# A change to a kernel

A Trainium2 kernel in Tile for eight cores. Each change is traced through the code before it is run; then its result is given, and at the end why.

## The inputs

From the reference program:

~~~python
D_MODEL = 1024
BATCH = 1
SEQ = 512
DEPTH = 1
ATTN_HEADS = 8
HEAD_DIM = 64
ATTN_WIDTH = ATTN_HEADS * HEAD_DIM
LRU_WIDTH = D_MODEL - ATTN_WIDTH
LRU_BLOCKS = 8
LRU_BLOCK_DIM = LRU_WIDTH // LRU_BLOCKS
MIX_WIDTH = ATTN_WIDTH + LRU_WIDTH
IN_WIDTH = 4 * ATTN_WIDTH + 2 * LRU_WIDTH
MOBA_BLOCK = 256
MOBA_TOPK = 3
QUERY_CHUNK = 8
CONV_WIDTH = 4
LRU_C = 8.0
ROPE_THETA = 10000.0
EPS = 1e-6
kernel_name = "hymba_moba_rglru_block"
_drawn_inputs = setup_float32
def setup_float32(seed: int = 0) -> dict:
    key = jax.random.key(0)
    ks = jax.random.split(key, 20)
    f32 = jnp.float32
    nrm = lambda k, shape, s: jax.random.normal(k, shape, f32) * s
    u = jax.random.uniform(ks[13], (DEPTH, LRU_WIDTH), f32, 0.9, 0.999)
    a0 = u ** (1.0 / LRU_C)
    lru_lambda = jnp.log(a0) - jnp.log1p(-a0)
    return {
        "x": nrm(ks[0], (BATCH, SEQ, D_MODEL), 1.0),
        "c": nrm(ks[1], (BATCH, D_MODEL), 1.0),
        "w_mod": nrm(ks[2], (DEPTH, D_MODEL, 3 * D_MODEL), 0.5 * D_MODEL ** -0.5),
        "b_mod": nrm(ks[3], (DEPTH, 3 * D_MODEL), 0.01),
        "norm_gain": 1.0 + nrm(ks[4], (DEPTH, D_MODEL), 0.02),
        "w_in": nrm(ks[5], (DEPTH, D_MODEL, IN_WIDTH), D_MODEL ** -0.5),
        "conv_w": nrm(ks[6], (DEPTH, CONV_WIDTH, LRU_WIDTH), CONV_WIDTH ** -0.5),
        "conv_b": nrm(ks[7], (DEPTH, LRU_WIDTH), 0.01),
        "w_rgate": nrm(ks[8], (DEPTH, LRU_BLOCKS, LRU_BLOCK_DIM, LRU_BLOCK_DIM), LRU_BLOCK_DIM ** -0.5),
        "b_rgate": nrm(ks[9], (DEPTH, LRU_BLOCKS, LRU_BLOCK_DIM), 0.01),
        "w_igate": nrm(ks[10], (DEPTH, LRU_BLOCKS, LRU_BLOCK_DIM, LRU_BLOCK_DIM), LRU_BLOCK_DIM ** -0.5),
        "b_igate": nrm(ks[11], (DEPTH, LRU_BLOCKS, LRU_BLOCK_DIM), 0.01),
        "lru_lambda": lru_lambda,
        "attn_out_gain": 1.0 + nrm(ks[14], (DEPTH, ATTN_WIDTH), 0.02),
        "lru_out_gain": 1.0 + nrm(ks[15], (DEPTH, LRU_WIDTH), 0.02),
        "w_out": nrm(ks[16], (DEPTH, MIX_WIDTH, D_MODEL), MIX_WIDTH ** -0.5),
        "final_gain": 1.0 + nrm(ks[17], (D_MODEL,), 0.02),
    }
def setup_float32(seed=0):
    import zlib
    import numpy as np
    out = dict(_drawn_inputs(seed))
    spreads = {}
    factors = {'b_mod': 6.109,
     'norm_gain': 8.0,
     'conv_b': 8.0,
     'w_rgate': 2.699,
     'b_rgate': 64.0,
     'b_igate': 64.0,
     'attn_out_gain': 34.192,
     'lru_out_gain': 32.214,
     'final_gain': 8.583}
    for name, (base, spread) in spreads.items():
        noise = np.random.default_rng([zlib.crc32(name.encode()), seed]).standard_normal(out[name].shape)
        drawn = base * np.exp(spread * noise) if base else spread * noise
        out[name] = __import__('jax').numpy.asarray(drawn.astype(out[name].dtype))
    for name, factor in factors.items():
        out[name] = (out[name] * factor).astype(out[name].dtype)
    return out
def setup_inputs():
    return {k: jnp.asarray(v).astype(jnp.bfloat16) for k, v in setup_float32(0).items()}
~~~

## The kernel

This version passes the check below. Lines that stand in the diff are not repeated here, as marked.

~~~python
# ... lines 1 to 3 stand in the diff
B = mybir.dt.bfloat16
H = mybir.dt.float16
# ... lines 6 to 11 stand in the diff
    return {
        "conv_w": (None, None, ALL),
        "conv_b": (None, ALL),
        "w_rgate": (None, ALL, None, None),
        "b_rgate": (None, ALL, None),
        "w_igate": (None, ALL, None, None),
        "b_igate": (None, ALL, None),
        "lru_lambda": (None, ALL),
        "attn_out_gain": (None, ALL),
        "lru_out_gain": (None, ALL),
    }
# ... lines 23 to 84 stand in the diff
            sp.dma_start(out=xres[h * 64:(h + 1) * 64, :], in_=ins["x"][0, bass.ds(pid * 64, 64), h * 512:(h + 1) * 512])
            sp.dma_start(out=fgb[h * 64:(h + 1) * 64, :], in_=ins["final_gain"][None, h * 512:(h + 1) * 512].to_broadcast([64, 512]))
        wo = T("wo", [128, 8, 1024], B)
        for r in range(0, 8, 2):
            for h in range(2):
                sp.dma_start(
                    out=wo[h * 64:(h + 1) * 64, r:r + 2, :],
                    in_=ins["w_out"][0, h * 512 + r * 64:h * 512 + (r + 2) * 64, :].rearrange("(r p) c -> p r c", p=64),
                )
# ... lines 94 to 340 stand in the diff
        z1 = T("z1", [128, 512], F)
        z2 = T("z2", [128, 512], F)
# ... lines 343 to 355 stand in the diff
        with tc.collective(replica_groups=GROUPS, shared_outs=[big[:]], sems=1, stream="out") as cc:
            cc.remote_dma_broadcast_einops(big[:], o[:], remote_sem=cc.sems[0], repeat="R p f -> S p R f")
            cc.wait_inc(cc.sems[0], 16, acquire=[big[:]])
        ov = out[0].rearrange("(r t) (h c) -> h t r c", r=8, h=2)
        sp.dma_start(out=ov[0], in_=big[0:64])
        s.dma_start(out=ov[1], in_=big[64:128])
~~~

## The check

Each version is built for the chip and then run in the instruction-level simulator with its race detector on. The run must end, and the outputs must be finite and agree with the reference within bounds. A version can fail by a data race, a semaphore race, a deadlock, NaN or inf, wrong values, a read of memory that it has not written, or a refusal by the build. The simulator fills memory that was never written with NaN and refuses most reads of bytes that still belong to an earlier tile. Tile gives a tile its slot at its first write; tiles of one tag take their slots in the order in which the code first writes them, while other ready work may be reordered; a deadlock over slots is found when the kernel is built. The race detector takes semaphore waits and drains, with what follows from them, as order. Queue order serves between TensorE's matmuls and transposes, except in the row-tile case below; on another engine it does not order a compute instruction's write after an earlier compute instruction's read, whatever the distance. It also counts as data races, when nothing orders them, two engines on one PSUM bank and 32-partition quadrant, reads included; two matmuls from different row tiles of one tiling mode into one bank and quadrant; and two Pool instructions in which different Q7 cores both read or both write the same 16 partitions, the cores being counted from each operand's start partition. A wait on an engine's compute instruction covers its earlier compute instructions. Most reads of SBUF or PSUM bytes last written under another tensor's name are refused, padding included.

## Change 1, to the kernel above

~~~diff
--- before.py
+++ after.py
@@ -1,3 +1,4 @@
+import math
 import numpy as np
 from concourse import mybir, bass
 F = mybir.dt.float32
@@ -6,6 +7,7 @@
 A = mybir.AluOpType
 AF = mybir.ActivationFunctionType
 AX = mybir.AxisListType
+ET = mybir.EngineType
 ALL = ("core_a", "core_b", "hbm")
 GROUPS = [list(range(8))]
 def input_shard_spec():
@@ -23,62 +25,52 @@
 def rope_table():
     pos = np.arange(512, dtype=np.float32)
     inv = 10000.0 ** (-np.arange(0, 64, 2, dtype=np.float32) / 64)
-    ang = pos[:, None] * inv[None, :].astype(np.float32)
+    ang = (pos[:, None] * inv[None, :].astype(np.float32)).T
     c, s = np.cos(ang), np.sin(ang)
-    t = np.stack([np.concatenate([c, c], 1), np.concatenate([s, -s], 1)], 1)
-    return np.ascontiguousarray(t.reshape(4, 128, 2, 64).transpose(1, 0, 2, 3).reshape(128, 512)).astype(np.float16)
+    t = np.stack([np.concatenate([c, c, c, c]), np.concatenate([s, -s, s, -s])], 1)
+    return np.ascontiguousarray(t.reshape(128, 1024)).astype(np.float16)
 def kernel(tc, ins, outs):
     nc = tc.nc
     v, s, g, t, sp = nc.vector, nc.scalar, nc.gpsimd, nc.tensor, nc.sync
     out = outs[0]
-    pid = nc.partition_id()
     with (
         tc.sbuf_pool(name="sb", bufs=1) as pool,
-        tc.tile_pool(name="ps", bufs=2, space=bass.MemoryType.PSUM) as pp,
+        tc.tile_pool(name="ps", bufs=8, space=bass.MemoryType.PSUM) as pp,
+        tc.manual_schedule(engines={ET.PE, ET.Activation, ET.DVE, ET.Pool, ET.SP}),
     ):
         def T(name, shape, dt):
             return pool.tile(shape, dt, name=name)
-        def P(tag, shape, dt=F):
-            return pp.tile(shape, dt, name=tag, tag=tag)
-        sm = T("sm", [40, 128], B)
-        g.dma_start(out=sm[0:8, :], in_=ins["c"][0].rearrange("(k p) -> k p", p=128))
-        g.dma_start(out=sm[8:16, :], in_=ins["norm_gain"][0].rearrange("(k p) -> k p", p=128))
-        g.dma_start(out=sm[16:40, :], in_=ins["b_mod"][0].rearrange("(k p) -> k p", p=128))
+        def P(name, shape, dt=F):
+            return pp.tile(shape, dt, name=name, tag="b")
+        x = [T(f"x{j}", [128, 1024], B) for j in range(4)]
+        sm = T("sm", [32, 128], B)
+        prm = T("prm", [10, 64], B)
+        s.dma_start(out=sm[0:8, :], in_=ins["c"][0].rearrange("(k p) -> k p", p=128))
+        s.dma_start(out=prm[8:9, :], in_=ins["lru_lambda"][:, :])
+        for j in range(4):
+            sp.dma_start(out=x[j][:], in_=ins["x"][0, j * 128:(j + 1) * 128, :])
+        pid = sp.partition_id()
         wm = T("wm", [128, 8, 256], B)
         sp.dma_start(out=wm[:], in_=ins["w_mod"][0, :, bass.ds(pid * 256, 256)].rearrange("(k p) c -> p k c", p=128))
-        x = [T(f"x{j}", [128, 1024], B) for j in range(4)]
-        for j in range(4):
-            sp.dma_start(out=x[j][:], in_=ins["x"][0, j * 128:(j + 1) * 128, :])
-        wraw = {}
-        rope = T("rope", [128, 4, 2, 64], H)
+        wg1 = T("wxv", [128, 8, 2, 64], B)
+        wg2 = T("wqk", [128, 8, 2, 64], B)
+        wg3 = T("wzz", [128, 8, 2, 64], B)
+        rope = T("rope", [128, 2, 512], H)
         rt = nc.inline_tensor(rope_table())
-        for name, g0 in (("lz", 4), ("qk", 0), ("vz", 2)):
-            w = T("w" + name, [128, 8, 2, 64], B)
-            for i in range(2):
-                sp.dma_start(
-                    out=w[:, :, i, :],
-                    in_=ins["w_in"][0, :, bass.ds(pid * 64 + (g0 + i) * 512, 64)].rearrange("(k p) c -> p k c", p=128),
-                )
-            wraw[name] = w
-            if name == "lz":
-                sp.dma_start(out=rope[:].rearrange("p a b c -> p (a b c)"), in_=rt[:])
-        lp = T("lp", [128, 16], B)
-        wg = T("wg", [64, 2, 64], B)
-        s.dma_start(out=wg[:, 0, :], in_=ins["w_rgate"][0, 0])
-        s.dma_start(out=wg[:, 1, :], in_=ins["w_igate"][0, 0])
-        s.dma_start(out=lp[0:64, 0:4], in_=ins["conv_w"][0].rearrange("k c -> c k"))
-        s.dma_start(out=lp[0:64, 4:5], in_=ins["conv_b"].rearrange("a c -> c a"))
-        s.dma_start(out=lp[64:128, 4:5], in_=ins["conv_b"].rearrange("a c -> c a"))
-        s.dma_start(out=lp[0:64, 5:6], in_=ins["b_rgate"][0].rearrange("a c -> c a"))
-        s.dma_start(out=lp[64:128, 5:6], in_=ins["b_igate"][0].rearrange("a c -> c a"))
-        s.dma_start(out=lp[0:64, 6:7], in_=ins["lru_lambda"].rearrange("a c -> c a"))
-        s.dma_start(out=lp[0:64, 7:8], in_=ins["lru_out_gain"].rearrange("a c -> c a"))
-        agb = T("agb", [128, 64], B)
-        s.dma_start(out=agb[:], in_=ins["attn_out_gain"][:, :].to_broadcast([128, 64]))
         wmg = T("wmg", [128, 8, 128], B)
+        def wload(w, i, grp):
+            sp.dma_start(
+                out=w[:, :, i, :],
+                in_=ins["w_in"][0, :, bass.ds(pid * 64 + grp * 512, 64)].rearrange("(k p) c -> p k c", p=128),
+            )
+        wload(wg1, 0, 4)
+        wload(wg1, 1, 2)
+        wload(wg2, 0, 0)
+        wload(wg2, 1, 1)
+        sp.dma_start(out=rope[:].rearrange("p b c -> p (b c)"), in_=rt[:])
+        wload(wg3, 0, 3)
+        wload(wg3, 1, 5)
         sp.dma_start(out=wmg[:], in_=ins["w_mod"][0, :, bass.ds(pid * 128 + 2048, 128)].rearrange("(k p) c -> p k c", p=128))
-        bmg = T("bmg", [128, 128], B)
-        sp.dma_start(out=bmg[:], in_=ins["b_mod"][:, bass.ds(pid * 128 + 2048, 128)].to_broadcast([128, 128]))
         xres = T("xres", [128, 512], B)
         fgb = T("fgb", [128, 512], B)
         for h in range(2):
@@ -94,247 +86,344 @@
         ones = T("ones", [128, 128], B)
         ident = T("ident", [128, 128], B)
         identh = T("identh", [128, 128], H)
+        perm = T("perm", [128, 128], H)
         maskq = T("maskq", [128, 128], B)
         maskk = T("maskk", [128, 128], B)
         zer = T("zer", [128, 128], B)
         istk = T("istk", [128, 64], F)
         sel = T("sel", [128, 128], F)
         pair = T("pair", [128, 128], F)
-        onesf = T("onesf", [128, 128], F)
-        mhalf = T("mhalf", [128, 4], F)
+        eps = T("eps", [128, 1], F)
+        one1 = T("one1", [128, 1], F)
+        lnh = T("lnh", [128, 1], F)
+        NEG = -1.0e30
         v.memset(ones[:], 1.0)
         v.memset(zer[:], 0.0)
-        v.memset(onesf[:], 1.0)
-        v.memset(mhalf[:], -0.5)
-        NEG = -1.0e30
         g.affine_select(ident[:], ones[:], [[-1, 128]], A.is_equal, 0.0, base=0, channel_multiplier=1)
-        v.tensor_copy(identh[:], ident[:])
+        g.dma_start(out=sm[8:16, :], in_=ins["norm_gain"][0].rearrange("(k p) -> k p", p=128))
+        g.dma_start(out=sm[16:32, :], in_=ins["b_mod"][0, 0:2048].rearrange("(k p) -> k p", p=128))
+        bg = T("bg", [8, 128], B)
+        g.dma_start(out=bg[:], in_=ins["b_mod"][0, 2048:3072].rearrange("(k p) -> k p", p=128))
+        g.dma_start(out=prm[0:4, :], in_=ins["conv_w"][0])
+        g.dma_start(out=prm[4:5, :], in_=ins["conv_b"][:, :])
+        g.dma_start(out=prm[5:6, :], in_=ins["b_rgate"][0])
+        g.dma_start(out=prm[6:7, :], in_=ins["b_igate"][0])
+        g.dma_start(out=prm[7:8, :], in_=ins["attn_out_gain"][:, :])
+        g.dma_start(out=prm[9:10, :], in_=ins["lru_out_gain"][:, :])
+        wgb = T("wgb", [128, 2, 128], B)
+        v.memset(eps[:], 1e-6)
+        v.memset(one1[:], 1.0)
+        v.memset(lnh[:], math.log(0.5))
+        v.memset(wgb[:], 0.0)
+        for i, n in enumerate(("w_rgate", "w_igate")):
+            for h in range(2):
+                g.dma_start(out=wgb[h * 64:(h + 1) * 64, i, h * 64:(h + 1) * 64], in_=ins[n][0, 0])
         g.affine_select(maskq[:], zer[:], [[-1, 128]], A.is_ge, NEG, base=0, channel_multiplier=1)
         g.affine_select(maskk[:], zer[:], [[1, 128]], A.is_ge, NEG, base=0, channel_multiplier=-1)
-        v.tensor_tensor(istk[:], ident[:, 0:64], ident[:, 64:128], A.add)
-        v.memset(sel[:], 0.0)
-        v.memset(sel[0:64, 0:64], 1.0)
-        v.memset(sel[64:128, 64:128], 1.0)
-        v.tensor_copy(pair[:, 0:64], istk[:])
-        v.tensor_copy(pair[:, 64:128], istk[:])
-        smt_p = P("tp", [128, 40], B)
-        t.transpose(smt_p[:], sm[:], ident[0:40, 0:40])
-        smt = T("smt", [128, 40], F)
+        v.tensor_copy(identh[:], ident[:])
+        cT_p = P("cT", [128, 8], B)
+        t.transpose(cT_p[:], sm[0:8, :], ident[0:8, 0:8])
+        cf = T("cf", [128, 8], F)
+        v.tensor_copy(cf[:], cT_p[:])
+        cm = T("cm", [128, 8], F)
+        v.tensor_scalar(cm[:], cf[:], -80.0, None, A.max)
+        ce = T("ce", [128, 8], F)
+        s.activation(ce[:], cm[:], AF.Exp, scale=-1.0)
+        cd1 = T("cd1", [128, 8], F)
+        v.tensor_scalar(cd1[:], ce[:], 1.0, None, A.add)
+        cr = T("cr", [128, 8], F)
+        v.reciprocal(cr[:], cd1[:])
+        cact = T("cact", [128, 8], H)
+        v.tensor_tensor(cact[:], cf[:], cr[:], A.mult)
+        xT = T("xT", [128, 8, 512], H)
+        hT = T("hT", [128, 8, 512], H)
+        ssA = T("ssA", [128, 4], F)
+        ssB = T("ssB", [128, 4], F)
+        bB = T("bB", [128, 4], F)
+        lx = T("lx", [128, 4], F)
+        rstd = T("rstd", [128, 4], F)
+        junkA = T("junkA", [128, 512], B)
+        junkB = T("junkB", [128, 512], B)
+        tps = {}
+        def sq(j):
+            c = slice(j, j + 1)
+            s.activation(junkA[:], x[j][:, 0:512], AF.Square, accum_out=ssA[:, c])
+            v.scalar_tensor_tensor(junkB[:], x[j][:, 512:1024], 1.0, x[j][:, 512:1024], A.mult, A.mult, accum_out=ssB[:, c])
+            v.tensor_scalar(bB[:, c], ssB[:, c], 1.0 / 1024, 1e-6, A.mult, A.add)
+        def xt(j):
+            c = slice(j, j + 1)
+            s.activation(lx[:, c], ssA[:, c], AF.Ln, scale=1.0 / 1024, bias=bB[:, c])
+            s.activation(rstd[:, c], lx[:, c], AF.Exp, scale=-0.5)
+            dg = T(f"dg{j}", [128, 128], H)
+            v.tensor_scalar(dg[:], ident[:], rstd[:, c], None, A.mult)
+            for h in range(2):
+                tps[j, h] = P(f"xp{j}{h}", [128, 4, 128])
+                for k in range(4):
+                    kk = h * 4 + k
+                    t.matmul(tps[j, h][:, k, :], x[j][:, kk * 128:(kk + 1) * 128], dg[:], start=(k == 0), stop=(k == 3), skip_group_check=True)
+        def xe(j):
+            v.tensor_copy(xT[:, 0:4, j * 128:(j + 1) * 128], tps[j, 0][:])
+            s.copy(xT[:, 4:8, j * 128:(j + 1) * 128], tps[j, 1][:])
+        sq(0)
+        xt(0)
+        sq(1)
+        xe(0)
+        xt(1)
+        sq(2)
+        smt_p = P("smtp", [128, 32], B)
+        t.transpose(smt_p[:], sm[:], ident[0:32, 0:32])
+        smt = T("smt", [128, 32], F)
         v.tensor_copy(smt[:], smt_p[:])
-        cth = T("cth", [128, 8], F)
-        chalf = T("chalf", [128, 8], F)
-        cact = T("cact", [128, 8], H)
-        s.activation(cth[:], smt[:, 0:8], AF.Tanh, scale=0.5)
-        v.tensor_scalar(chalf[:], smt[:, 0:8], 0.5, None, A.mult)
-        v.scalar_tensor_tensor(cact[:], cth[:], 1.0, chalf[:], A.add, A.mult)
-        mod_p = P("mi", [128, 2])
+        pm_p = P("pmp", [128, 10])
+        for h in range(2):
+            t.matmul(pm_p[h * 64:(h + 1) * 64, :], prm[:], ident[0:10, 0:10], start=True, stop=True, skip_group_check=True)
+        pm = T("pm", [128, 10], F)
+        v.tensor_copy(pm[:], pm_p[:])
+        xe(1)
+        xt(2)
+        sq(3)
+        xe(2)
+        xt(3)
+        lam = pm[:, 8:9]
+        lab = T("lab", [128, 1], F)
+        lex = T("lex", [128, 1], F)
+        lln = T("lln", [128, 1], F)
+        lmx = T("lmx", [128, 1], F)
+        spl = T("spl", [128, 1], F)
+        c4 = T("c4", [128, 1], F)
+        c4n = T("c4n", [128, 1], F)
+        c8n = T("c8n", [128, 1], F)
+        v.scalar_tensor_tensor(lab[:], lam, -1.0, lam, A.mult, A.max)
+        s.activation(lex[:], lab[:], AF.Exp, scale=-1.0)
+        s.activation(lln[:], lex[:], AF.Ln, bias=one1[:])
+        v.tensor_scalar(lmx[:], lam, -1.0, 0.0, A.mult, A.max)
+        mod_p = P("modp", [128, 2])
         for m in range(2):
             for k in range(8):
-                t.matmul(mod_p[:, m:m + 1], wm[:, k, m * 128:(m + 1) * 128], cact[:, k:k + 1], start=(k == 0), stop=(k == 7))
+                t.matmul(mod_p[:, m:m + 1], wm[:, k, m * 128:(m + 1) * 128], cact[:, k:k + 1], start=(k == 0), stop=(k == 7), skip_group_check=True)
         mod = T("mod", [128, 2], F)
         v.tensor_copy(mod[:], mod_p[:])
         modx = T("modx", [128, 8, 2], F)
         with tc.collective(replica_groups=GROUPS, shared_outs=[modx[:]], sems=1, stream="mod") as cc:
-            inc = cc.remote_dma_broadcast_einops(modx[:], mod[:], remote_sem=cc.sems[0], repeat="R p f -> S p R f")
+            cc.remote_dma_broadcast_einops(modx[:], mod[:], remote_sem=cc.sems[0], repeat="R p f -> S p R f")
             cc.wait_inc(cc.sems[0], 16, acquire=[modx[:]])
+        xe(3)
+        v.tensor_tensor(spl[:], lln[:], lmx[:], A.add)
+        v.tensor_scalar(c4[:], spl[:], 4.0, None, A.mult)
+        v.tensor_scalar(c4n[:], spl[:], -4.0, None, A.mult)
+        v.tensor_scalar(c8n[:], spl[:], -8.0, None, A.mult)
+        hb = T("hb", [128, 2], F)
+        v.tensor_scalar(hb[:], pm[:, 5:7], 0.5, None, A.mult)
+        ag5 = T("ag5", [128, 1], F)
+        lg5 = T("lg5", [128, 1], F)
+        v.tensor_scalar(ag5[:], pm[:, 7:8], 0.5, None, A.mult)
+        v.tensor_scalar(lg5[:], pm[:, 9:10], 0.5, None, A.mult)
+        cd = T("cd", [64, 4, 64], B)
+        for k in range(4):
+            v.tensor_scalar(cd[:, k, :], ident[0:64, 0:64], pm[0:64, k:k + 1], None, A.mult)
         mm = T("mm", [128, 16], F)
         v.tensor_tensor(mm[:], modx[:].rearrange("p r f -> p (r f)"), smt[:, 16:32], A.add)
-        shb = T("shb", [128, 8], B)
         G = T("G", [128, 8], F)
         v.scalar_tensor_tensor(G[:], mm[:, 8:16], 1.0, smt[:, 8:16], A.add, A.mult)
-        v.tensor_copy(shb[:], mm[:, 0:8])
-        xT = [T(f"xT{j}", [128, 8, 128], B) for j in range(4)]
-        ssx = T("ssx", [128, 4], F)
-        junk = T("junk", [128, 1024], B)
+        for k in range(8):
+            if k in (3, 7):
+                s.activation(hT[:, k, :], xT[:, k, :], AF.Identity, scale=G[:, k:k + 1], bias=mm[:, k:k + 1])
+            else:
+                v.tensor_scalar(hT[:, k, :], xT[:, k, :], G[:, k:k + 1], mm[:, k:k + 1], A.mult, A.add)
+        def proj(name, w, ks=range(8), p=None):
+            p = p or P(name, [128, 512])
+            wf = w[:].rearrange("p k a b -> p k (a b)")
+            for k in ks:
+                t.matmul(p[:], wf[:, k, :], hT[:, k, :], start=(k == 0), stop=(k == 7))
+            return p
+        xv = proj("xv", wg1)
+        xl = T("xl", [64, 515], B)
+        v.memset(xl[:, 0:3], 0.0)
+        s.copy(xl[:, 3:515], xv[0:64, :])
+        vT = T("vT", [64, 512], B)
+        s.copy(vT[:], xv[64:128, :])
+        pv = perm[:].rearrange("p (a b c) -> p a b c", a=2, b=2)
+        iv = ident[:].rearrange("p (a b c) -> p a b c", a=2, b=2)
+        for b in range(2):
+            v.tensor_copy(pv[:, :, b, :], iv[:, :, 1 - b, :])
+        qk = proj("qk", wg2, range(0, 4))
+        cp = P("cp", [128, 256])
+        for k in range(4):
+            for h in range(2):
+                t.matmul(cp[h * 64:(h + 1) * 64, :], cd[:, k, :], xl[:, k + 256 * h:k + 256 * h + 256], start=(k == 0), stop=(k == 3), skip_group_check=True)
+        proj("qk", wg2, range(4, 8), qk)
+        xc = T("xc", [128, 256], B)
+        s.activation(xc[:], cp[:], AF.Identity, bias=pm[:, 4:5])
+        gp = P("gp", [128, 2, 256])
+        for i in range(2):
+            t.matmul(gp[:, i, :], wgb[:, i, :], xc[:], start=(i == 0), stop=(i == 1), skip_group_check=True)
+        mA = T("mA", [128, 512], H)
+        mB = T("mB", [128, 512], H)
+        v.tensor_tensor(mA[:], qk[:], rope[:, 0, :], A.mult)
+        v.tensor_tensor(mB[:], qk[:], rope[:, 1, :], A.mult)
+        th = T("th", [128, 2, 256], F)
+        s.activation(th[:, 0, :], gp[:, 0, :], AF.Tanh, scale=0.5, bias=hb[:, 0:1])
+        s.activation(th[:, 1, :], gp[:, 1, :], AF.Tanh, scale=0.5, bias=hb[:, 1:2])
+        aa = T("aa", [128, 256], F)
+        a2 = T("a2", [128, 256], F)
+        tt = T("tt", [128, 256], F)
+        s.activation(tt[:], th[:, 0, :], AF.Tanh, scale=c4[:], bias=c4[:])
+        s.activation(a2[:], th[:, 0, :], AF.Exp, scale=c8n[:], bias=c8n[:])
+        zz = proj("zz", wg3, range(0, 4))
+        qkr = P("qkr", [128, 512])
+        t.matmul(qkr[:], identh[:], mA[:], start=True, stop=False)
+        t.matmul(qkr[:], perm[:], mB[:], start=False, stop=True)
+        qT = T("qT", [64, 512], H)
+        kT = T("kT", [64, 512], H)
+        s.copy(qT[:], qkr[0:64, :])
+        v.tensor_copy(kT[:], qkr[64:128, :])
+        proj("zz", wg3, range(4, 8), zz)
+        gx = T("gx", [128, 256], B)
+        ww = T("ww", [128, 256], F)
+        v.scalar_tensor_tensor(gx[:], th[:, 1, :], 1.0, xc[:], A.add, A.mult)
+        v.scalar_tensor_tensor(ww[:], a2[:], 1.0, tt[:], A.add, A.mult)
+        s.activation(aa[:], th[:, 0, :], AF.Exp, scale=c4n[:], bias=c4n[:])
+        thz = T("thz", [128, 512], F)
+        sz = T("sz", [128, 512], B)
+        s.activation(thz[:], zz[:], AF.Tanh, scale=0.5)
+        lw = T("lw", [128, 256], F)
+        nn = T("nn", [128, 256], B)
+        s.activation(lw[:], ww[:], AF.Ln)
+        s.activation(nn[:], lw[:], AF.Exp, scale=0.5, bias=lnh[:])
+        vt_p = P("vtp", [128, 4, 64], B)
         for j in range(4):
-            tp = P("tp", [128, 8, 128], B)
-            for k in range(8):
-                t.transpose(tp[:, k, :], x[j][:, k * 128:(k + 1) * 128], ident[:])
-            if j % 2 == 0:
-                v.tensor_copy(xT[j][:], tp[:])
-            else:
-                s.copy(xT[j][:], tp[:])
-            s.activation(junk[:], x[j][:], AF.Square, accum_out=ssx[:, j:j + 1])
-        msx = T("msx", [128, 4], F)
-        rstd = T("rstd", [128, 4], F)
-        v.tensor_scalar(msx[:], ssx[:], 1.0 / 1024, 1e-6, A.mult, A.add)
-        g.tensor_tensor(rstd[:], msx[:], mhalf[:], A.pow)
-        vz = T("vz", [128, 4, 129], B)
-        v.memset(vz[:, :, 0:1], 1.0)
-        lz = T("lz", [128, 4, 128], B)
-        qkf = T("qkf", [128, 4, 128], F)
-        qkT = T("qkT", [64, 2, 512], H)
-        dst = {"lz": lambda j: lz[:, j, :], "qk": lambda j: qkf[:, j, :], "vz": lambda j: vz[:, j, 1:129]}
-        for name in ("lz", "qk", "vz"):
-            w = wraw[name][:].rearrange("p k a b -> p k (a b)")
-            ws = T("ws" + name, [128, 8, 128], H)
-            for k in range(8):
-                v.tensor_scalar(ws[:, k, :], w[:, k, :], G[:, k:k + 1], None, A.mult)
-            bp = P("mi", [128, 128])
-            for k in range(8):
-                t.matmul(bp[:], shb[:, k:k + 1].to_broadcast([128, 128]), w[:, k, :], start=(k == 0), stop=(k == 7))
-            bb = T("bb" + name, [128, 128], F)
-            s.copy(bb[:], bp[:])
-            for j in range(4):
-                pj = P("pj", [128, 128])
-                for k in range(8):
-                    t.matmul(pj[:], xT[j][:, k, :], ws[:, k, :], start=(k == 0), stop=(k == 7))
-                v.scalar_tensor_tensor(dst[name](j), pj[:], rstd[:, j:j + 1], bb[:], A.mult, A.add)
-                if name == "qk":
-                    e = g if j < 2 else v
-                    m = T(f"rm{j}", [128, 2, 2, 64], F)
-                    qr = T(f"qr{j}", [128, 2, 64], H)
-                    e.tensor_tensor(
-                        m[:],
-                        qkf[:, j, :].rearrange("p (a c) -> p a c", a=2)[:, None, :, :].to_broadcast([128, 2, 2, 64]),
-                        rope[:, j, :, None, :].to_broadcast([128, 2, 2, 64]),
-                        A.mult,
-                    )
-                    e.tensor_tensor(qr[:, :, 0:32], m[:, 0, :, 0:32], m[:, 1, :, 32:64], A.add)
-                    e.tensor_tensor(qr[:, :, 32:64], m[:, 0, :, 32:64], m[:, 1, :, 0:32], A.add)
-                    tp = P("tp", [64, 2, 128], H)
-                    for i in range(2):
-                        t.transpose(tp[:, i, :], qr[:, i, :], identh[:])
-                    s.copy(qkT[:, :, j * 128:(j + 1) * 128], tp[:])
-            if name == "lz":
-                spl = T("spl", [64, 1], F)
-                c4 = T("c4", [64, 1], F)
-                c4n = T("c4n", [64, 1], F)
-                s.activation(spl[:], lp[0:64, 6:7], AF.Softplus, scale=-1.0)
-                v.tensor_scalar(c4[:], spl[:], 4.0, None, A.mult)
-                v.tensor_scalar(c4n[:], spl[:], -4.0, None, A.mult)
-                lpf = T("lpf", [128, 8], F)
-                v.tensor_copy(lpf[0:64, :], lp[0:64, 0:8])
-                v.tensor_copy(lpf[64:128, 4:6], lp[64:128, 4:6])
-                hb = T("hb", [128, 1], F)
-                v.tensor_scalar(hb[:], lpf[:, 5:6], 0.5, None, A.mult)
-                g5 = T("g5", [64, 1], F)
-                v.tensor_scalar(g5[:], lpf[0:64, 7:8], 0.5, None, A.mult)
-                cd = T("cd", [64, 4, 128], B)
-                for k in range(4):
-                    for h in range(2):
-                        v.tensor_scalar(cd[:, k, h * 64:(h + 1) * 64], ident[0:64, 0:64], lpf[0:64, k:k + 1], None, A.mult)
-                lzT = P("tp", [128, 512], B)
-                for j in range(4):
-                    t.transpose(lzT[:, j * 128:(j + 1) * 128], lz[:, j, :], ident[:])
-                xl = T("xl", [64, 515], B)
-                v.memset(xl[:, 0:3], 0.0)
-                s.copy(xl[:, 3:515], lzT[0:64, :])
-                thz = T("thz", [128, 512], F)
-                szl = T("szl", [64, 512], B)
-                s.activation(thz[64:128, :], lzT[64:128, :], AF.Tanh, scale=0.5)
-                v.scalar_tensor_tensor(szl[:], thz[64:128, :], 1.0, lzT[64:128, :], A.add, A.mult)
-                cp = P("mi", [128, 512])
-                for k in range(4):
-                    t.matmul(cp[:], cd[:, k, :], xl[:, k:k + 512], start=(k == 0), stop=(k == 3))
-                xc = T("xc", [128, 512], B)
-                s.activation(xc[:], cp[:], AF.Identity, bias=lpf[:, 4:5])
-                gp = P("mi", [128, 512])
-                t.matmul(gp[:], wg[:].rearrange("p a b -> p (a b)"), xc[0:64, :], start=True, stop=True)
-                th = T("th", [128, 512], F)
-                s.activation(th[:], gp[:], AF.Tanh, scale=0.5, bias=hb[:])
-                aa = T("aa", [64, 512], F)
-                s.activation(aa[:], th[0:64, :], AF.Exp, scale=c4n[:], bias=c4n[:])
-                tt = T("tt", [64, 512], F)
-                s.activation(tt[:], th[0:64, :], AF.Tanh, scale=c4[:], bias=c4[:])
-                a2 = T("a2", [64, 512], F)
-                g.tensor_tensor(a2[:], aa[:], aa[:], A.mult)
-                gx = T("gx", [64, 512], B)
-                v.scalar_tensor_tensor(gx[:], th[64:128, :], 1.0, xc[64:128, :], A.add, A.mult)
-                ww = T("ww", [64, 512], F)
-                v.scalar_tensor_tensor(ww[:], a2[:], 1.0, tt[:], A.add, A.mult)
-                nn = T("nn", [64, 512], B)
-                s.activation(nn[:], ww[:], AF.Sqrt, scale=0.25)
-                u = T("u", [64, 512], B)
-                v.tensor_tensor(u[:], nn[:], gx[:], A.mult)
-                hh = T("hh", [64, 512], F)
-                v.tensor_tensor_scan(hh[:], aa[:], u[:], 0.0, A.mult, A.add)
-                mixf = T("mixf", [128, 8, 33], F)
-                mix = mixf[:].bitcast(B)
-                v.scalar_tensor_tensor(
-                    mix[64:128, :, 0:64],
-                    hh[:].rearrange("p (a b) -> p a b", a=8), g5[:], szl[:].rearrange("p (a b) -> p a b", a=8), A.mult, A.mult)
-                hsq = T("hsq", [64, 512], B)
-                s.activation(hsq[:], hh[:], AF.Square)
-                ssl = P("mi", [128, 4])
-                for j in range(4):
-                    t.matmul(ssl[:, j:j + 1], hsq[:, j * 128:(j + 1) * 128], ones[0:64, 0:1], start=True, stop=True)
-                mixs = mixf[:].rearrange("p (j e) c -> p j e c", e=2)[:, :, :, 32]
-                for e in range(2):
-                    v.tensor_copy(mixs[64:128, :, e], ssl[e * 64:(e + 1) * 64, :])
-        ag5 = T("ag5", [128, 64], F)
-        v.tensor_scalar(ag5[:], agb[:], 0.5, None, A.mult)
-        ssa = T("ssa", [128, 4], F)
-        for j in range(4):
+            t.transpose(vt_p[:, j, :], vT[:, j * 128:(j + 1) * 128], ident[0:64, 0:64])
+        v1 = T("v1", [128, 4, 128], B)
+        g.memset(v1[:, :, 64:128], 1.0)
+        v.tensor_copy(v1[:, :, 0:64], vt_p[:])
+        Ss, STs, PTs, Ds = {}, {}, {}, {}
+        def smm(j):
             n = (j + 1) * 128
-            S = P("s", [128, n])
-            t.matmul(S[:], qkT[:, 0, j * 128:n], qkT[:, 1, 0:n], start=True, stop=False)
+            S = Ss[j] = P(f"S{j}", [128, n])
+            t.matmul(S[:], qT[:, j * 128:n], kT[:, 0:n], start=True, stop=False)
             t.matmul(S[:, j * 128:n], ident[:], maskq[:], start=False, stop=True)
+        def dmx(j):
             mx = T(f"mx{j}", [128, 1], F)
-            v.reduce_max(mx[:], S[:], AX.X)
-            D = T(f"D{j}", [128, 128], B)
-            v.tensor_scalar(D[:], ident[:], mx[:], -1.0, A.mult, A.mult)
-            ST = P("s", [128, j + 1, 128])
+            v.reduce_max(mx[:], Ss[j][:], AX.X)
+            Ds[j] = T(f"D{j}", [128, 128], B)
+            v.tensor_scalar(Ds[j][:], ident[:], mx[:], -1.0, A.mult, A.mult)
+        def stmm(j):
+            n = (j + 1) * 128
+            ST = STs[j] = P(f"ST{j}", [128, j + 1, 128])
             for i in range(j + 1):
-                t.matmul(ST[:, i, :], qkT[:, 1, i * 128:(i + 1) * 128], qkT[:, 0, j * 128:n], start=(i == 0), stop=False, skip_group_check=True)
+                t.matmul(ST[:, i, :], kT[:, i * 128:(i + 1) * 128], qT[:, j * 128:n], start=(i == 0), stop=False, skip_group_check=True)
             t.matmul(ST[:, j, :], ident[:], maskk[:], start=False, stop=False, skip_group_check=True)
-            t.matmul(ST[:], ones[:], D[:, None, :].to_broadcast([128, j + 1, 128]), start=False, stop=True, skip_group_check=True)
-            PT = T(f"PT{j}", [128, j + 1, 128], B)
-            s.activation(PT[:], ST[:], AF.Exp, scale=0.125)
-            zt = T(f"zt{j}", [128, 64], F)
-            zg = T(f"zg{j}", [128, 64], F)
-            sz = T(f"sz{j}", [128, 64], F)
-            s.activation(zt[:], vz[:, j, 65:129], AF.Tanh, scale=0.5)
-            g.tensor_tensor(zg[:], vz[:, j, 65:129], ag5[:], A.mult)
-            v.scalar_tensor_tensor(sz[:], zt[:], 1.0, zg[:], A.add, A.mult)
-            O = P("pj", [128, 65])
+        def stm(j):
+            t.matmul(STs[j][:], ones[:], Ds[j][:, None, :].to_broadcast([128, j + 1, 128]), start=False, stop=True, skip_group_check=True)
+        def ex(j):
+            PTs[j] = T(f"PT{j}", [128, j + 1, 128], B)
+            s.activation(PTs[j][:], STs[j][:], AF.Exp, scale=0.125)
+        OT = P("OT", [128, 512])
+        def omm(j):
             for i in range(j + 1):
-                t.matmul(O[:], PT[:, i, :], vz[:, i, 0:65], start=(i == 0), stop=(i == j))
-            rl = T(f"rl{j}", [128, 1], F)
-            v.reciprocal(rl[:], O[:, 0:1])
-            aj = T(f"aj{j}", [128, 64], B)
-            v.scalar_tensor_tensor(aj[:], O[:, 1:65], rl[:], sz[:], A.mult, A.mult)
-            oj = T(f"oj{j}", [128, 64], B)
-            s.activation(oj[:], O[:, 1:65], AF.Square, scale=rl[:], accum_out=ssa[:, j:j + 1])
-            aT = P("tp", [64, 128], B)
-            t.transpose(aT[:], aj[:], ident[:])
-            v.tensor_copy(mix[0:64, 2 * j:2 * j + 2, 0:64], aT[:].rearrange("p (a b) -> p a b", a=2))
-        for e in range(2):
-            v.tensor_copy(mixs[0:64, :, e], ssa[e * 64:(e + 1) * 64, :])
-        gp2 = P("mi", [128, 128])
-        for k in range(8):
-            t.matmul(gp2[:], cact[:, k:k + 1].to_broadcast([128, 128]), wmg[:, k, :], start=(k == 0), stop=(k == 7))
-        gs = T("gs", [128, 128], B)
-        v.tensor_tensor(gs[:], gp2[:], bmg[:], A.add)
-        gx8 = T("gx8", [128, 8, 128], B)
-        with tc.collective(replica_groups=GROUPS, shared_outs=[gx8[:]], sems=1, stream="gate") as cc:
-            cc.remote_dma_broadcast_einops(gx8[:], gs[:], remote_sem=cc.sems[0], repeat="R p f -> S p R f")
-            cc.wait_inc(cc.sems[0], 16, acquire=[gx8[:]])
-        gbc = T("gbc", [128, 512], B)
-        for h in range(2):
-            g.tensor_copy(gbc[h * 64:(h + 1) * 64, :].rearrange("p (r c) -> p r c", r=4), gx8[h * 64:(h + 1) * 64, h * 4:h * 4 + 4, :])
+                t.matmul(OT[:, j * 128:(j + 1) * 128], v1[:, i, :], PTs[j][:, i, :], start=(i == 0), stop=(i == j), skip_group_check=True)
+        mixf = T("mixf", [128, 8, 33], F)
+        mix = mixf[:].bitcast(B)
+        rec = T("rec", [64, 512], F)
+        at = T("at", [64, 512], F)
+        sqm = T("sqm", [128, 512], B)
+        ssp = P("ssp", [128, 8])
+        u = T("u", [128, 256], B)
+        hh = T("hh", [128, 512], F)
+        def fin(e):
+            c = slice(e * 256, e * 256 + 256)
+            v.reciprocal(rec[:, c], OT[64:128, c])
+            v.tensor_tensor(at[:, c], OT[0:64, c], rec[:, c], A.mult)
+            s.activation(sqm[0:64, c], at[:, c], AF.Square)
+            v.scalar_tensor_tensor(mix[0:64, e * 4:e * 4 + 4, 0:64], at[:, c].rearrange("p (a b) -> p a b", a=4), ag5[0:64, :],
+                                   sz[0:64, c].rearrange("p (a b) -> p a b", a=4), A.mult, A.mult)
+            for d in range(e * 4, e * 4 + 4):
+                t.matmul(ssp[0:64, d:d + 1], sqm[0:64, d * 64:(d + 1) * 64], ones[0:64, 0:1], start=True, stop=True, skip_group_check=True)
+        def scan(e):
+            c = slice(e * 256, e * 256 + 256)
+            p = slice(e * 64, e * 64 + 64)
+            v.tensor_tensor_scan(hh[64:128, c], aa[p, :], u[p, :], 0.0 if e == 0 else hh[64:128, 255:256], A.mult, A.add)
+        smm(3)
+        smm(2)
+        stmm(3)
+        dmx(3)
+        stm(3)
+        v.tensor_tensor(u[:], nn[:], gx[:], A.mult)
+        dmx(2)
+        ex(3)
+        stmm(2)
+        stm(2)
+        smm(1)
+        smm(0)
+        scan(0)
+        dmx(1)
+        omm(3)
+        ex(2)
+        stmm(1)
+        stm(1)
+        dmx(0)
+        ex(1)
+        omm(2)
+        stmm(0)
+        stm(0)
+        ex(0)
+        scan(1)
+        omm(1)
+        v.scalar_tensor_tensor(sz[:], thz[:], 1.0, zz[:], A.add, A.mult)
+        fin(1)
+        omm(0)
+        s.activation(sqm[64:128, :], hh[64:128, :], AF.Square)
+        v.scalar_tensor_tensor(mix[64:128, :, 0:64], hh[64:128, :].rearrange("p (a b) -> p a b", a=8), lg5[64:128, :],
+                               sz[64:128, :].rearrange("p (a b) -> p a b", a=8), A.mult, A.mult)
+        for d in range(8):
+            t.matmul(ssp[64:128, d:d + 1], sqm[64:128, d * 64:(d + 1) * 64], ones[64:128, 0:1], start=True, stop=True, skip_group_check=True)
+        fin(0)
+        v.tensor_copy(mixf[:, :, 32], ssp[:])
         mrf = T("mrf", [128, 8, 33], F)
         mr = mrf[:].bitcast(B)
         with tc.collective(replica_groups=GROUPS, shared_outs=[mrf[:]], sems=1, stream="mix") as cc:
             cc.remote_dma_broadcast_einops(mrf[:], mixf[:], remote_sem=cc.sems[0], rearrange="R p S f -> S p R f")
             cc.wait_inc(cc.sems[0], 16, acquire=[mrf[:]])
+        gt_p = P("gtp", [128, 1])
+        for k in range(8):
+            t.matmul(gt_p[:], wmg[:, k, :], cact[:, k:k + 1], start=(k == 0), stop=(k == 7))
+        gsb = T("gsb", [128, 1], F)
+        v.tensor_copy(gsb[:], gt_p[:])
+        gx8 = T("gx8", [128, 8, 1], F)
+        with tc.collective(replica_groups=GROUPS, shared_outs=[gx8[:]], sems=1, stream="gate") as cc:
+            cc.remote_dma_broadcast_einops(gx8[:], gsb[:], remote_sem=cc.sems[0], repeat="R p f -> S p R f")
+            cc.wait_inc(cc.sems[0], 16, acquire=[gx8[:]])
+        bgT_p = P("bgT", [128, 8], B)
+        t.transpose(bgT_p[:], bg[:], ident[0:8, 0:8])
+        gcol = T("gcol", [128, 8], H)
+        v.tensor_tensor(gcol[:], gx8[:, :, 0], bgT_p[:], A.add)
+        gb_p = P("gbp", [128, 4, 128])
+        for q in range(4):
+            for h in range(2):
+                t.matmul(gb_p[h * 64:(h + 1) * 64, q, :], gcol[:, h * 4 + q:h * 4 + q + 1].to_broadcast([128, 64]), identh[:], start=(q == 0), stop=(q == 3), skip_group_check=True)
+        gbc = T("gbc", [128, 512], H)
+        s.copy(gbc[:].rearrange("p (a b) -> p a b", a=4), gb_p[:])
+        g.tensor_tensor(istk[:], ident[:, 0:64], ident[:, 64:128], A.add)
+        g.memset(sel[:], 0.0)
+        g.memset(sel[0:64, 0:64], 1.0)
+        g.memset(sel[64:128, 64:128], 1.0)
+        g.tensor_copy(pair[:, 0:64], istk[:])
+        g.tensor_copy(pair[:, 64:128], istk[:])
         st = T("st", [128, 1], F)
         v.tensor_reduce(st[:], mrf[:, :, 32], AX.X, A.add)
         rs = T("rs", [128, 1], F)
         rs2 = T("rs2", [128, 1], F)
-        eps = T("eps", [128, 1], F)
-        v.memset(eps[:], 1e-6)
-        s.activation(rs[:], st[:], AF.Sqrt, scale=1.0 / 512, bias=eps[:])
-        v.reciprocal(rs2[:], rs[:])
+        s.activation(rs[:], st[:], AF.Ln, scale=1.0 / 512, bias=eps[:])
+        s.activation(rs2[:], rs[:], AF.Exp, scale=-0.5)
         D2 = T("D2", [128, 64], F)
         v.tensor_scalar(D2[:], istk[:], rs2[:], None, A.mult)
-        bcp = P("mi", [128, 64])
+        bcp = P("bcp", [128, 64])
         t.matmul(bcp[:], sel[:], D2[:], start=True, stop=True)
         bc = T("bc", [128, 64], B)
         v.tensor_copy(bc[:], bcp[:])
         ms = T("ms", [128, 8, 64], B)
         v.tensor_tensor(ms[:], mr[:, :, 0:64], bc[:, None, :].to_broadcast([128, 8, 64]), A.mult)
-        Y = P("s", [128, 512])
+        Y = P("Y", [128, 512])
         for r in range(8):
             for h in range(2):
                 t.matmul(Y[h * 64:(h + 1) * 64, :], ms[:, r, :], wo[:, r, h * 512:(h + 1) * 512], start=(r == 0), stop=(r == 7), skip_group_check=True)
@@ -343,13 +432,13 @@
         v.tensor_tensor(z1[:], Y[:], gbc[:], A.mult)
         v.tensor_tensor(z2[:], z1[:], xres[:], A.add)
         fss = T("fss", [128, 1], F)
-        s.activation(junk[:, 0:512], z2[:], AF.Square, accum_out=fss[:])
-        fp = P("mi", [128, 1])
+        s.activation(junkA[:], z2[:], AF.Square, accum_out=fss[:])
+        fp = P("fp", [128, 1])
         t.matmul(fp[:], pair[:], fss[:], start=True, stop=True)
         fr = T("fr", [128, 1], F)
         fr2 = T("fr2", [128, 1], F)
-        s.activation(fr[:], fp[:], AF.Sqrt, scale=1.0 / 1024, bias=eps[:])
-        v.reciprocal(fr2[:], fr[:])
+        s.activation(fr[:], fp[:], AF.Ln, scale=1.0 / 1024, bias=eps[:])
+        s.activation(fr2[:], fr[:], AF.Exp, scale=-0.5)
         o = T("o", [128, 512], B)
         v.scalar_tensor_tensor(o[:], z2[:], fr2[:], fgb[:], A.mult, A.mult)
         big = T("big", [128, 8, 512], B)
~~~

### Trace

1. The hunks in order.
- Header: adds `math`, `ET`, and the rope table turned to [128, 2, 512].
- Pools: PSUM goes to one tag `b` with 8 slots. `manual_schedule` is added, and `pid` exists only on `sp`.
- Loads: `sm` becomes [32,128], with new `prm` [10,64], `bg` and `wgb`; weights regrouped as `wg1`, `wg2`, `wg3`.
- Front: `c` silu by Exp, row norms by Ln/Exp, transposes by matmul with `dg`, and modulation applied into `hT`.
- Projections come out transposed. The LRU is folded on 128 partitions as two token halves; `Sqrt` becomes `Ln` plus `Exp`.
- Attention: `OT` [128,512] with a ones block in `v1`; sums in `ssp`.
- Tail: gate column through `gcol`; `istk`, `sel` and `pair` built on Pool; the final roots by Ln/Exp.

2. Does any engine but `sp` use `pid`? The printed uses are `wm`, `wload`, `wmg` and the `x` rows of `xres`, all `sp.dma_start`. None is left on another engine.

3. Rows of `sm`: c at 0:8, gain at 8:16, `b_mod[0, 0:2048]` at 16:32, so 32 rows are filled and `ident[0:32, 0:32]` fits. The early `cT` transpose reads only rows 0:8. `prm` rows: 0:4, 4, 5, 6, 7, 8, 9, all ten written. `pm` columns follow: 4 conv bias, 5:7 gate biases, 7 attention gain, 8 lambda, 9 LRU gain. `wgb` is zeroed whole before the four diagonal DMAs.

4. PSUM slots, counted in program order. `cT`, then `xp00` and `xp01`, freed by `xe(0)`; `xp10` and `xp11` come later, with `smtp` and `pmp` before `xe(1)`: four live. Middle: `zz` lives from `proj("zz"...)` to `sz`. At `smm(2)`, `zz`, S3, S2 are live; `stmm(3)` makes four; `dmx(3)`, `dmx(2)`, `ex(3)` free three. Then ST2, S1, S0 and `OT` make five with `zz`. Last: `zz` goes at `sz`, before `ssp` is first written. With slots drawn from the free ones the count stays below 8 and every release precedes the need in the text. No cycle appears.

5. Accumulation bits. `xp`: `start=(k == 0)` clears the bank once; k = 1..3 write other columns with clear bits, so they overwrite. `gp`, `gb_p` and `ST` follow the same idiom. In `cp` and `pm_p` the halves lie in quadrants 0-1 and 2-3, and each has its own start; the Trainium skill's PSUM page makes the zero region bank times quadrants written. `OT`: omm(3) ends before omm(2) starts, and so on to omm(0); a start clears bits, not data. `qk` and `zz` are split around other matmuls, but those go to other banks.

6. Row tiles in `ssp`: `sqm[0:64]` writes partitions 0:64, `sqm[64:128]` writes 64:128. The quadrants differ, so the row-tile rule is not met.

7. Values of the front. `x[j]` block transposed times `dg` gives feature by token, scaled by rstd. `hT = xT*G + shift` for all eight k (3 and 7 on ScalarE). Groups 4, 2 | 0, 1 | 3, 5 match xl, v, q, k, attention z, LRU z. The convolution reads `xl[:, k+256h : k+256h+256]`: for h=1, k=3 it is 259:515, the end exactly. `xl[:, 0:3]` is zeroed.

8. The scan. Half 0 uses `aa[0:64]`, half 1 `aa[64:128]`, with the start value `hh[64:128, 255:256]` written by half 0. SBUF inputs share a start partition in each call, and the order is scan(0), scan(1).

9. Is the new root safe? Lines: `tt` = Tanh(c4*th + c4); `a2` = Exp(c8n*th + c8n); `ww = (a2 + 1)*tt`; then `s.activation(lw[:], ww[:], AF.Ln)` and `nn` = Exp(0.5*lw + lnh). The old line was `AF.Sqrt, scale=0.25`, which takes 0 without harm. The question is whether `ww` can be exactly 0. That needs `th[:, 0, :]` to be exactly -1, which makes `c4*(-1) + c4` zero, `tt` zero and `ww = 2*0 = 0`.

10. Size of the gate input. `norm_gain` is multiplied by 8, so h has spread near 8. `w_in` has spread D^-0.5, so the LRU input is near 8 too. Four taps of spread 0.5 keep it near 8. `w_rgate` has spread 64^-0.5 times 2.699 over 64 inputs, so the gate sum has spread near 22, and the tanh argument, halved, near 11. The bias adds about 0.64 to the gate sum.

11. An fp32 tanh rounds to -1 once its argument is below about -9. With spread 11 that is roughly a fifth of the elements, thousands out of 64 x 512. `th` is F, so it holds -1.0 and `ww` holds 0.0 there. `AF.Ln` of zero is -inf, and `lw` takes it. No clamp or added constant stands between `ww` and Ln; the other logs have `bB`, `one1` or `eps` as bias.

12. What follows the infinity: 0.5*(-inf) + lnh is -inf, and the Trainium skill's ScalarE page gives Exp of -Inf as 0. So `nn` would be 0, the right value, and the outputs could stay finite. The fault is therefore an infinity on the way, in `lw`, and not a wrong number. The stated check names finite outputs; whether an intermediate infinity stops the run is not settled by the printed text.

13. Softmax: the -1e30 masks stay finite and Exp gives 0. The shift in `D` is the same for all keys of a query, so its rounding cancels. `OT[64:128]` is positive because the row maximum contributes.

14. Pool in the tail: `g.memset(sel[:])` gives partitions 64:80 to core 4, while `g.memset(sel[64:128, 64:128])` gives them to core 0. These overlap in bytes, so Tile tracks a write after write and must order them. `g.tensor_copy(pair[:, 0:64], ...)` then writes partitions 64:80 with core 4 again, into another tensor; its only Pool producer is `istk`, which is earlier. If the detector counts partitions and not bytes, nothing printed orders that pair. This stays a possible second fault.

15. The gate column: `gx8[:, :, 0]` is rank r's 128 columns, `bgT` the bias of block r, and `gb_p` half h, block q takes `gcol` column 4h+q. This is the old layout of `gbc`.

16. Weighing. Indices, slots and bits close. The zero in `ww` is close to certain on this input on every schedule, and its Ln gives -inf before the mix exchange; the Pool partition question comes later and depends on the detector's grain. The forecast is an infinity on the way at `lw`, with a pass left open if only outputs are tested.

Verdict before the run: it produces NaN or inf (chance of passing: 40 in 100).

### Result

The version produced NaN or inf.

~~~text
concourse.bass_interp.WorkerFailure: Worker process crashed during simulation: 1 (exit code 1), 2 (exit code 1), 3 (exit code 1), 4 (exit code 1), 5 (exit code 1), 6 (exit code 1), 7 (exit code 1), 8 (exit code 1)
Worker 1 raised bass_rust.NonfiniteError: dt.float32@ww_429_set:[[256, 128], [1, 256]]_acted has 7854 nonfinite elements, 23.968505859375%
(The other workers' errors are in this exception's `raised`, and on stderr.)
~~~

## Trying a fix

Steps 9 to 11 found this. Worker 1 names `ww`, read through an activation: 7854 of 128 x 256 = 32768 elements, or 23.97%, are nonfinite, near step 11's fifth. A positive floor under `ww` before `AF.Ln` is needed; the other logs have positive biases.

~~~diff
--- before.py
+++ after.py
@@ -289,4 +289,5 @@
         lw = T("lw", [128, 256], F)
         nn = T("nn", [128, 256], B)
+        v.tensor_scalar(ww[:], ww[:], 1e-12, None, A.max)
         s.activation(lw[:], ww[:], AF.Ln)
         s.activation(nn[:], lw[:], AF.Exp, scale=0.5, bias=lnh[:])
~~~

With the floor, Ln returns about -27.6 where the gate is shut, and `nn` becomes 5e-7 instead of 0, far below what bf16 outputs resolve. The maximum also catches a value just under zero. It adds no tile and no PSUM slot. What remains is a fault hidden behind this one: the Pool writes to `sel` from step 14, which were not reached, or a wrong value in the tail. Chance of passing: 70 in 100.

The patched version passed the check.

The pass confirms that the zero in `ww` was the only fault the check met. The patch cures it and keeps Ln and Exp; the version was not run on a chip. The smallest nonzero `ww`, near 6e-11, lies above the floor. The price is one more VectorE instruction before the logarithm; a floor on `tt` would serve too. "Which were not reached" is shown by no message.

## Why change 1 failed

The rule comes from the failing run: a nonfinite value stops the run where an activation makes it, not only at the outputs. Before the change `AF.Sqrt, scale=0.25` took the same zeros and gave zero, so these lines needed no floor.

On a chip nothing printed shows harm. If Ln of zero is -inf there, the next Exp gives the wanted 0: the Trainium skill's ScalarE page measured Exp of -Inf as 0.

The trace in hindsight. The forecast of the trace was right, and steps 9 to 11 decided it. The recount agrees: 8 x 2.699 = 21.6, halved 10.8. Two counts of step 4 are off, without weight. In program order `dmx(1)` reads S1 for the last time before `omm(3)` first writes `OT`, so four banks are live there and not five. The copy into `smt` likewise reads `smt_p` for the last time before `pm_p` is first written, so three banks are live before `xe(1)` and not four.

The failing run settles the doubt in step 12, "whether an intermediate infinity stops the run": it does, at the Ln itself, before any exchange of the mix. Step 14's "possible second fault", the Pool writes to `sel` and `pair`, stands unchanged in the patched version, so the check does not object to it. What spares those writes is not printed.

To carry over. When a square root is rewritten as Ln followed by Exp, check whether its operand can be exactly zero on the given inputs, for instance through a saturated tanh that cancels against its own bias. The root takes zero, while the simulator stops at the Ln.
